# A change to a kernel

A Trainium2 kernel in raw Bass. Each change is traced through the code before it is run; then its result is given, and at the end why.

## The inputs

From the reference program:

~~~python
D_MODEL = 1024
BATCH = 1
SEQ = 256
DEPTH = 1
FOX_HEADS = 8
FOX_HEAD_DIM = 128
FOX_WIDTH = FOX_HEADS * FOX_HEAD_DIM
FOX_BLOCK = 128
GDN_HEADS = 8
GDN_HEAD_K = 128
GDN_HEAD_V = 128
GDN_K_WIDTH = GDN_HEADS * GDN_HEAD_K
GDN_V_WIDTH = GDN_HEADS * GDN_HEAD_V
GDN_CONV = 4
GDN_CONV_CH = 2 * GDN_K_WIDTH + GDN_V_WIDTH
GDN_CHUNK = 64
D_FF = 2816
FFN_CONV = 3
EPS = 1e-6
IN_SIZES = (FOX_WIDTH, FOX_WIDTH, FOX_WIDTH, FOX_HEADS,
            GDN_K_WIDTH, GDN_K_WIDTH, GDN_V_WIDTH, GDN_HEADS, GDN_HEADS, GDN_V_WIDTH,
            D_MODEL, D_MODEL)
D_IN = sum(IN_SIZES)
GRID_W = 64
NA_WIDTH = D_MODEL // 2
NA_HEADS = 8
NA_HEAD_DIM = NA_WIDTH // NA_HEADS
WIN_ROWS_MAX = 8
WIN_COLS = 16
POOL_WIDTH = D_MODEL - NA_WIDTH
POOL_WINDOWS = (2, 4, 8, 16)
POOL_GROUPS = len(POOL_WINDOWS)
POOL_GROUP_DIM = POOL_WIDTH // POOL_GROUPS
MIX_WIDTH = NA_WIDTH + POOL_WIDTH
IN_WIDTH = 3 * NA_WIDTH + POOL_WIDTH
D_FF_2 = -(-8 * D_MODEL // (3 * 256)) * 256
def setup_inputs(seed=0):
    out = dict(first_inputs(seed))
    for name, value in second_inputs(seed + 1).items():
        if name != "x":
            out[name + "_2"] = value
    return out
def setup_inputs(seed=0):
    import zlib
    import numpy as np
    out = dict(_drawn_inputs(seed))
    spreads = {}
    factors = {'gdn_norm': 2.929,
     'norm1_g_2': 4.546,
     'q_norm_g_2': 8.0,
     'k_norm_g_2': 8.0,
     'rpb_2': 19.992,
     'pool_scale_2': 5.232,
     'norm2_g_2': 12.524}
    for name, (base, spread) in spreads.items():
        noise = np.random.default_rng([zlib.crc32(name.encode()), seed]).standard_normal(out[name].shape)
        drawn = base * np.exp(spread * noise) if base else spread * noise
        out[name] = __import__('jax').numpy.asarray(drawn.astype(out[name].dtype))
    for name, factor in factors.items():
        out[name] = (out[name] * factor).astype(out[name].dtype)
    return out
~~~

## The kernel

This version passes the check below. Parts that the changes do not touch are left out, as marked.

~~~python
from contextlib import ExitStack
import numpy as np
import concourse.bass as bass
from concourse import mybir
F32 = mybir.dt.float32
F32R = mybir.dt.float32r
ALU = mybir.AluOpType
ACT = mybir.ActivationFunctionType
AX = mybir.AxisListType
P = 128
T = 256
TT = T // P
# ... lines 13 to 17 left out
FF = 2816
KF = FF // P
PW = 256
WIDE = 2 * PW
HALF = 4
# ... lines 23 to 42 left out
for _name, _n in (("norm_mix", KD), ("norm_ffn", KD), ("norm1", KD), ("norm2", KD), ("norm_final", KD), ("gconv", 24 * 4),
                  ("fconv", 2 * KF * 3), ("gdn_norm", 1), ("pool_scale", 4), ("qg", 1), ("kg", 1),
# ... lines 45 to 54 left out
N_CONSTS = _at
GK, GQ, GV = 1, 0, 2
CONV_ORDER = [("k", 2), ("z", 0), ("k", 3), ("q", 0), ("z", 0), ("q", 1), ("q", 2), ("z", 1),
              ("q", 3), ("v", 0), ("z", 1), ("v", 1), ("v", 2), ("v", 3)]
KINDS = {"k": GK, "q": GQ, "v": GV}
DOWN_ORDER = [(k, c) for k in range(0, KF - 6, HALF) for c in range(2)] + [(k, c) for c in range(2) for k in (16, 20)]
GROUPS = 4
DOWN2_ORDER = [(16, 0), (16, 1), (20, 0), (20, 1)]
BLOCKS = ("b11", "b12", "b21", "b22")
GROUP_ORDER = [(None, "b11", "b21", "b22", "t3", "t1", "t2", "t4"),
               (None, "b11", "b21", "b22", "t3", "t1", "t2", "t4"),
               ("b11", "b21", "b22", "t3", "t1", "t2", "t4"),
# ... lines 67 to 75 stand in the diff
def panels():
    out = []
    def add(product, x, fm, w, k0, kt, c0):
        out.append((product, x, "fm" if fm else "tm", w, k0, kt, c0, PW))
    def add_wide(product, x, w, k0, kt, c0, apart=PW):
        out.append((product, x, "wide", w, k0, kt, c0, apart))
    for k in (0, HALF):
        for j in range(2):
            add(("k", j), "mix", True, "w_in", k, HALF, C_GK + j * PW)
    for i, (kind, j) in enumerate(CONV_ORDER):
        c0 = {"k": C_GK, "q": C_GQ, "v": C_GV, "z": C_GZ}[kind]
        if kind == "z":
            add_wide((kind, j), "mix", "w_in", HALF * CONV_ORDER[:i].count((kind, j)), HALF, c0 + j * WIDE)
        else:
            out.append(((kind, j), "mix", "hl", "w_in", 0, KD, c0 + j * PW, PW))
    for j in range(2):
        for k in (0, HALF):
            add_wide(("fv", j), "mix", "w_in", k, HALF, C_FV + j * WIDE)
    for j in range(4):
        for kind, c0 in (("fq", C_FQ), ("fk", C_FK)):
            add((kind, j), "mix", True, "w_in", 0, KD, c0 + j * PW)
    for kind, x, w, c0 in (("gate_f", "mix", "w_in", C_GF), ("gate_g", "mix", "w_in", C_GG),
                           ("branch_f", "yf", "w_branch_fox", 0), ("branch_g", "yg", "w_branch_gdn", 0)):
        for c in range(2):
            for k in (0, HALF):
                add_wide((kind, c), x, w, k, HALF, c0 + c * WIDE)
    for k in (0, HALF):
        for c in range(2):
            add_wide(("out", c), "y", "w_out", k, HALF, c * WIDE)
    for k in (0, HALF):
        for s in range(2):
            add(("up", s, 0), "ffn", True, "w_up", k, HALF, s * FF)
    for j in range(1, KF // 2):
        for s in range(2):
            add(("up", s, j), "ffn", True, "w_up", 0, KD, s * FF + j * PW)
    for k, c in DOWN_ORDER:
        add_wide(("down", c), "act", "w_down", k, min(HALF, KF - k), c * WIDE)
    for kind, j, c in (("qk2", 0, 0), ("qk2", 1, 1), ("u2", 0, 6), ("v2", 0, 4)):
        for k in (0, HALF):
            add_wide((kind, j), "norm1", "w_in_2", k, HALF, c * PW, 2 * PW if kind == "qk2" else PW)
    for k in (4, 0):
        for c in range(2):
            add_wide(("out2", c), "pooled" if k else "na", "w_out_2", k, HALF, c * WIDE)
    for k in (0, HALF):
        for s, w in enumerate(("w_gate_2", "w_up_2")):
            out.append((("up2", s, 0), "norm2", "hl", w, k, HALF, 0, PW))
    for j in range(1, KF // 2):
        for s, w in enumerate(("w_gate_2", "w_up_2")):
            out.append((("up2", s, j), "norm2", "hl", w, 0, KD, j * PW, PW))
    for k, c in DOWN2_ORDER:
        add_wide(("down2", c), "act2", "w_down_2", k, min(HALF, KF - k), c * WIDE)
    return out
PLAN = panels()
HALVES = [(i, k, min(n, p[5] - k)) for i, p in enumerate(PLAN) for n in (2 if p[2] == "wide" else HALF,)
          for k in range(0, p[5], n)]
def with_blocks(halves):
    plain = [x for x in halves if PLAN[x[0]][0][0] != "down2"]
    down2 = iter(halves[len(plain):])
    return plain + [next(down2) if b is None else (None, g, b) for g, order in enumerate(GROUP_ORDER) for b in order] \
        + list(down2)
HALVES = with_blocks(HALVES)
BLOCK_AT = {(g, b): n + 1 for n, (i, g, b) in enumerate(HALVES) if i is None}
EARLY = (4, 5, 6)
LANDED = [16 * sum(1 + (PLAN[j][7] != PW) for j in range(i % 3, i + 1, 3) if j != 3 and j not in EARLY)
# ... lines 140 to 142 left out
END = {PLAN[i][0]: n + 1 for n, (i, _, _) in enumerate(HALVES) if i is not None}
LAST_HALF = {i: n for n, (i, _, _) in enumerate(HALVES) if i is not None}
FIRST_HALF = {p[0]: min(n for n, (i, _, _) in enumerate(HALVES) if i is not None and PLAN[i][0] == p[0]) for p in PLAN}
DOWN2_BANKS = [("down2", c, m) for c in range(2) for m in range(TT)] + [("p1",), ("p5",), ("p6",), ("p7",)]
TOUCHES = {key: [n + 1 for n, (i, _, b) in enumerate(HALVES)
# ... lines 148 to 150 left out
SEQ = [("k", 0), ("k", 1)] + [q for i, p in enumerate(CONV_ORDER) if p not in CONV_ORDER[i + 1:]
# ... lines 152 to 154 left out
CONV_AT = {COPY_AT[p]: c for c, p in enumerate(CONVS)}
Z_AT = {COPY_AT[p]: p[1] for p in SEQ if p[0] == "z"}
CONV_BOTH = [c for c, p in enumerate(CONVS) if p not in (("k", 0), ("k", 1))]
SQUARED = [c for c, p in enumerate(CONVS) if p[0] != "v"]
SQUARED_K = [c for c in SQUARED if CONVS[c][0] == "k"]
FOX_AT = {45 + 3 * hh: hh for hh in range(HEADS)}
UP_AT = {}
for _j in range(KF // 2):
    for _s in range(2):
        UP_AT.setdefault(END["up", _s, _j] if _j else END["up", 1, 0], []).append((_s, _j))
TAP_AT = {(END["up", s, j] + 2 if j else END["up", 1, 0] + 2 + s): (s, j) for s in range(2) for j in range(KF // 2)}
TAPS_END = END["up", 1, KF // 2 - 1] + 1
# ... lines 167 to 173 stand in the diff
        UP2_AT.setdefault(END["up2", _s, _j], []).append((_s, _j))
TAIL2_AT = {(END["up2", 1, j] + 1): j for j in range(KF // 2)}
RPB_AT = [END["up", 1, j] for j in (3, 4, 5, 6)]
MASK_AT = [END["up", 1, KF // 2 - 1] + 4 + i for i in range(HEADS)]
QK_AT = {END["qk2", j]: j for j in range(2)}
NA0 = END["qk2", 0] + 6
NA_AT = {NA0 + i: [i] for i in range(6)} | {END["v2", 0]: [6, 7], END["v2", 0] + 1: [8], END["v2", 0] + 2: [9],
                                             END["v2", 0] + 3: [10], END["v2", 0] + 4: [11, 12]}
VALUES_AT = {7: [0], 8: [1], 12: [2, 3]}
SCORES_AT = {0: [0, 1], 4: [2], 6: [3]}
POOL_AT = {3: 0, 4: 1, 5: 2, 6: 3}
GV_ABS, GV_BETA, GV_COEF, GV_LG, GV_ROW, GV_GC, GV_KDEC = 3, 4, 5, 23, 24, 26, 27
GA_EXP, GA_BETA, GA_COEF, GA_KDEC, GA_MINUS_EGC = 1, 2, 3, 4, 6
def build(nc, a, out, scratch_a, scratch_x, scratch_c, scratch_w):
    ctx = ExitStack()
    with ctx:
        def sem(name):
            return ctx.enter_context(nc.semaphore(name))
        BASE, UNIT = 16512, 8192
        def at(name, shape, unit, dt=F32, skip=0):
            return nc.alloc_sbuf_tensor_at(name, shape, dt, offset=BASE + int(unit * UNIT) + skip)[:]
        x_halves = at("x_halves", [P, 2, KD, T], 1, F32R)
        xhi, xlo = x_halves[:, 0], x_halves[:, 1]
        raw = [at(f"panel_raw{i}", [P, KD * PW], 3 + i) for i in range(3)]
        raw_early = [at(f"panel_raw_early{i}", [P, KD * PW], 21 + i) for i in range(len(EARLY))]
        whi = [at(f"panel_hi{i}", [P, HALF * PW], 6 + i / 2, F32R) for i in range(4)]
        wlo = [at(f"panel_lo{i}", [P, HALF * PW], 8 + i / 2, F32R) for i in range(4)]
# ... lines 201 to 235 left out
        acth = at("act_hi", [P, KF, T], 11, F32R)
        actl = at("act_lo", [P, KF, T], 13.75, F32R)
        ff_acc = [[at(f"ff_gate{i}", [P, 2, T], 10, skip=4096 * i),
                   at(f"ff_val{i}", [P, 2, T], 10, skip=4096 * i + 2048)] for i in range(2)]
        ff_raw = [at(f"ff_raw{i}", [P, 2, T], 17, skip=2048 * i) for i in range(3)]
        ff_tanh = [at(f"ff_tanh{i}", [P, 2, T], 18, skip=2048 * i) for i in range(4)]
        f2_tanh = [at(f"f2_tanh{i}", [P, 2, T], 17, skip=2048 * i) for i in range(4)]
        qk2 = at("qk2", [P, 2, TT, 2, PW], 17)
        v2, u2 = at("v2", [P, TT, NA_W], 18), at("u2", [P, TT, NA_W], 18.5)
        q2T = at("q2T", [P, 4, T], 19)
        k2T = at("k2T", [P, 4, T], 19.5)
        bias2 = at("bias2", [P, HEADS, TT, T], 20)
        band = at("band", [P, 4, TT, T], 22)
        wpool = at("wpool", [P, 4, P], 23)
        poolT = at("poolT", [P, 4, T], 23.25)
        gain_final = at("gain_final", [P, D], 19.5)
# ... lines 252 to 257 stand in the diff
        sum_u, sum_v, minus_w, p5_less_v = [at(f"block_sum{i}", [P, WIDE], 10, skip=2048 * i) for i in range(4)]
        mixh, mixl = at("mix_hi", [P, KD, T], 11, F32R), at("mix_lo", [P, KD, T], 12, F32R)
        na_p = [at(f"na_p{i}", [P, TT, T], 13, skip=2048 * i) for i in range(4)]
        na_pT = [at(f"na_pT{i}", [P, TT, T], 14, skip=2048 * i) for i in range(HEADS)]
        small_at = [BASE + 25 * UNIT]
        def small(name, shape, dt=F32, bytes_=4):
            n = bytes_
            for s in shape[1:]:
                n *= s
            t = nc.alloc_sbuf_tensor_at(name, shape, dt, offset=small_at[0])[:]
            small_at[0] += -(-n // 32) * 32
            return t
        norm_row = nc.alloc_sbuf_tensor_at("norm_row", [P, T], F32, offset=small_at[0])[:]
# ... lines 271 to 284 left out
        norm_junk = [at(f"norm_junk{m}", [P, WIDE], 10, skip=2048 * m) for m in range(2)]
        norm_gain = [at(f"norm_gained{i}", [P, TT, WIDE], 0, skip=4096 * i) for i in range(2)]
# ... lines 287 to 316 left out
        def col2(i):
            return slice(i * PW, (i + 1) * PW)
        def wide(i):
            return slice(i * WIDE, (i + 1) * WIDE)
# ... lines 321 to 327 left out
        def tile_of(t_, n_):
            return t_.rearrange("p (h t) d -> p h t d", t=2)[:, :, n_, :]
# ... lines 330 to 345 left out
        def fconv(s, j, c, back):
            w = PARAMS["fconv"][0] + (s * KF + 2 * j + c) * 3 + 2 - back
# ... lines 348 to 355 left out
        s_x = [[sem(f"x_landed{m}_{c}") for c in range(2)] for m in range(TT)]
# ... lines 357 to 362 left out
        s_hi, s_lo, s_half = sem("half_hi_split"), sem("half_lo_split"), sem("half_multiplied")
# ... lines 364 to 394 left out
        s_fox_exp, s_fox_rec, s_fox_norm = sem("fox_exp"), sem("fox_reciprocal"), sem("fox_normalised")
        s_yf_hi = sem("yf_hi")
        s_gate_f, s_gate_g, s_mixed, s_y_hi = (sem(n) for n in ("gate_f_affine", "gate_g_affine", "mixed", "y_hi"))
        s_h_in = sem("x_again_landed")
        s_rpb, s_band, s_wpool, s_gain = (sem(f"{n}_landed") for n in ("rpb", "band", "wpool", "gain_final"))
        s_rpb_masked = sem("rpb_masked")
        s_f_acc, s_f_taps, s_f_tanh, s_f_stt, s_f_mul, s_f_hi, s_f_lo = (
            sem(f"ffn_{n}") for n in ("copied", "taps", "tanh", "silu", "product", "hi", "lo"))
        s_n_sq, s_n_ss, s_n_ms, s_n_rs, s_n_tok = (sem(f"qk2_{n}") for n in ("squares", "sums", "means", "rsqrt",
                                                                            "normalised"))
        s_na_exp, s_na_rec, s_na_norm = (sem(f"na_{n}") for n in ("exp", "reciprocal", "normalised"))
        s_na_hi, s_pool_hi = sem("na_hi"), sem("pooled_hi")
# ... lines 407 to 413 stand in the diff
        banks = [ctx.enter_context(nc.psum_tensor(f"bank{i}", [P, 512], F32))[:, :] for i in range(8)]
        place, uses, fill, times = {}, [0] * 8, {}, [0] * 8
        rings = {"few": [0, 1], "conv": [4, 0, 1], "fox": [2, 3], "side": [4, 5, 6, 7], "gemm": [0, 1, 2, 3]}
        ring_at = dict.fromkeys(rings, 0)
        def bank_for(ring, key):
            n = rings[ring][ring_at[ring] % len(rings[ring])]
            ring_at[ring] += 1
            place[key] = (n, uses[n])
            uses[n] += 1
            return banks[n]
        def bank_of(key):
            return banks[place[key][0]]
# ... lines 426 to 440 left out
        def product(key):
            return s_half, END[key]
        def product_of(key, m):
            return product(key) if m else filled((*key, 0))
        def down2_done(c, m):
            n = TOUCHES["down2", c, m][-1]
            return (s_half, n) if m or HALVES[n - 1][0] is None else filled(("down2", c, 0))
# ... lines 448 to 465 left out
        def panel_view(flat, how, k0, kt):
            n = WIDE if how == "wide" else PW
            return flat[:, k0 * n:(k0 + kt) * n].rearrange("p (k c) -> p k c", c=n)
        def raw_view(i, k0, kt):
            buf = raw_early[EARLY.index(i)] if i in EARLY else raw[i % 3]
            return panel_view(buf, PLAN[i][2], k0 + (HALF if i == 3 else 0), kt)
# ... lines 472 to 475 left out
        def block_rows(g, b):
            r, c = int(b[1]) - 1, int(b[2]) - 1
            w = weights["w_down_2"][g * HALF * P:(g + 1) * HALF * P, wide(c)]
            return w.rearrange("(k r p) c -> r k p c", r=2, p=P)[r]
        def sum_rows(g, t_):
            return scratch_w[g, WEIGHT_SUMS.index(t_)].rearrange("(k p) c -> k p c", p=P)
        def block_source(g, b):
            return (block_rows(g, b) if b in BLOCKS else sum_rows(g, b)).rearrange("k p c -> p k c")
        def block_view(t_):
            return t_.rearrange("p (k c) -> p k c", c=WIDE)
# ... lines 486 to 495 left out
        X_OF = {"mix": (xhi, xlo), "ffn": (xhi, xlo), "norm1": (xhi, xlo), "norm2": (xhi, xlo), "yf": (yfh, yfl),
# ... lines 497 to 499 left out
        def x_ready(x, kx):
            j = kx // 2
            if x in ("mix", "ffn", "norm1", "norm2"):
# ... lines 503 to 509 left out
            if x == "act":
                return s_f_lo, j + 1
# ... lines 512 to 519 left out
        def tensor_program(e):
# ... lines 521 to 535 left out
            def block_product(n):
                _, g, b = HALVES[n - 1]
# ... lines 538 to 540 left out
                for k in range(2):
                    j = 2 * g + k
                    if b in ("b11", "b21", "t4"):
                        x_ready_for("act2", 2 * j)
                        tile, tokens = {"b11": (2 * j, 0), "b21": (2 * j + 1, 0), "t4": (2 * j + 1, 1)}[b]
                        xh, xl = (x_[:, tile, tokens * P:(tokens + 1) * P] for x_ in (acth, actl))
                    else:
# ... lines 548 to 550 left out
                        which = {"t1": SUM_1, "t2": SUM_2, "t3": SUM_3, "b22": SUM_4}[b]
                        xh, xl = (x_[:, j, which, :] for x_ in (act_sums_hi, act_sums_lo))
                    for m, (xx, ww) in enumerate(((xh, hi), (xl, hi), (xh, lo))):
                        i_ = mm(o, xx, ww[:, k, :], first and k == 0 and m == 0, last and k == 1 and m == 2)
                i_.then_inc(s_half, 1)
            def down2_product(n):
                i, k0, kt = HALVES[n - 1]
                (_, c), x, how, _, kp, _, _, _ = PLAN[i]
                hi, lo = (panel_view(w[(n - 1) % 4], how, 0, kt) for w in (whi, wlo))
                e.wait_ge(s_lo, n)
                for j in range(TT):
                    o, first, last = down2_bank(n, ("down2", c, j))
                    js = slice(j * P, (j + 1) * P)
                    for k in range(kt):
                        kx = kp + k0 + k
                        x_ready_for(x, kx)
                        for m, (xx, ww) in enumerate(((acth, hi), (actl, hi), (acth, lo))):
# ... lines 568 to 571 left out
                i_.then_inc(s_half, 1)
            def gemm(n):
                i, k0, kt = HALVES[n - 1]
                if n == END["up2", 1, KF // 2 - 1] + 1:
# ... lines 576 to 582 left out
                key, x, how, _, kp, _, _, _ = PLAN[i]
# ... lines 584 to 591 left out
                for j, ks, landed in [(j, ks, landed) for ks, landed in
                                      (((range(2), (s_lo_1st, 1)), (range(2, HALF), (s_lo, 1))) if n == 1 else
# ... lines 594 to 602 left out
                    for k in ks:
                        kx = kp + k0 + k
                        if x == "mix" and kx < HALF:
# ... lines 606 to 608 left out
                        elif (x, kx // 2) not in waited:
# ... lines 610 to 615 left out
                        for m, (xx, ww) in enumerate(((xh, hi), (xl, hi), (xh, lo))):
# ... lines 617 to 620 left out
                i_.then_inc(s_half, 1)
# ... lines 622 to 684 left out
            def gates_pe(stage):
                key = ("gates", stage)
# ... lines 687 to 689 left out
                if stage == 0:
# ... lines 691 to 694 left out
                if stage == 1:
# ... lines 696 to 699 left out
                if stage == 2:
# ... lines 701 to 705 left out
                if stage == 3:
# ... lines 707 to 761 left out
            def px_32(b):
# ... lines 763 to 767 left out
                for u in range(8):
                    for g in range(2):
                        r, to = of_64(g, 0), of_64(g, 1)
                        i_ = mm(bank[to, u], AT[r, 8 * b + u, to], X[r, 8 * b + u, 0:32])
                i_.then_inc(will_fill(key), 1)
            def xp_32(b):
# ... lines 774 to 778 left out
                for u in range(8):
                    for g in range(2):
                        r, to = of_64(g, 1), of_64(g, 0)
                        i_ = mm(bank[to, u], PX[1][r, 8 * b + u, 0:32], XT[r, 8 * b + u, r])
# ... lines 783 to 812 left out
            def four(name, b, terms):
# ... lines 814 to 817 left out
                for u in range(4):
                    ts = terms(4 * b + u)
                    for m, (l, r) in enumerate(ts):
# ... lines 821 to 825 left out
            def solve_first():
                for bb in range(2):
                    e.wait_ge(*emptied(("xp", 2, bb)))
                for c, (kind, _) in enumerate(CONVS):
# ... lines 830 to 894 left out
            def na_scores(pair):
# ... lines 896 to 902 left out
                for m in range(TT):
                    for p0, hh in zip((0, NA_DIM), heads):
# ... lines 905 to 932 left out
            def pool_mean(g):
# ... lines 934 to 941 left out
                for m, to in enumerate((slice(0, P + POOL_REACH), slice(P - POOL_REACH, T))):
                    i_ = mm(bank[:, to], u2[:, m, gs], band[:, g, m, to], m == 0, m == 1)
# ... lines 944 to 953 left out
            for _ in range(WARM_UP):
# ... lines 955 to 962 left out
            for n in range(1, STEPS + 1):
# ... lines 964 to 1027 left out
                for x, kind in (("ffn", "out"), ("norm1", "down"), ("norm2", "out2")):
# ... lines 1029 to 1052 left out
        def scalar_program(e):
            def copy(o, i_, scale=1.0):
                return e.activation(o, i_, ACT.Copy, scale=scale)
            def split(n):
# ... lines 1057 to 1059 left out
                if i is None:
                    g, b = k0, kt
                    e.wait_ge(*block_landed(g, b))
                    e.wait_ge(s_half, n - 4)
                    copy(whi[(n - 1) % 4], block_buffer(g, b)).then_inc(s_hi, 1)
                    return
                e.wait_ge(*raw_landed(i))
                if n > 4:
                    e.wait_ge(s_half, n - 4)
                how = PLAN[i][2]
                copy(panel_view(whi[(n - 1) % 4], how, 0, kt), raw_view(i, k0, kt)).then_inc(s_hi, 1)
            def row_squares(sums, src, order):
                if order > 1:
                    e.wait_ge(s_sq_act, order - 1)
                e.activation(norm_junk[0][:, 0:src.shape[-1]], src[:, 0, :], ACT.Square,
# ... lines 1075 to 1080 stand in the diff
                    i_ = copy(xhi[:, f, :], b3[:, k, :], gain[:, f:f + 1])
                i_.then_inc(s_xhi, 1)
            def row_factor(x):
                e.wait_ge(*filled(("row", x)))
                copy(norm_row, bank_of(("row", x))[:, 0:T]).then_inc(empties(("row", x)), 1)
            def tmp_free(m):
                if m >= 4:
                    p = SEQ[m - 4]
                    if p[0] == "z":
                        e.wait_ge(*emptied(p))
                    elif p[0] == "v":
                        e.wait_ge(*filled(("conv_turn", CONVS.index(p))))
# ... lines 1093 to 1108 left out
            def conv_copy(c):
# ... lines 1110 to 1112 left out
                e.wait_ge(*product(p))
# ... lines 1114 to 1199 left out
            def fox_exp(hh):
                nm, sums = fox_stats(hh)
                e.wait_ge(*emptied(("fox_s", hh)))
                for m, s in enumerate(FOX_PARTS):
# ... lines 1204 to 1214 left out
            def fox_project(kind, j):
                e.wait_ge(*product((kind, j)))
# ... lines 1217 to 1226 left out
            def ffn_copy(s, j):
                if j >= 2:
                    e.wait_ge(s_f_mul, j - 1)
                e.wait_ge(*emptied(("up", s, j)))
# ... lines 1231 to 1233 left out
            def ffn_tanh(j):
                if j >= 4:
                    e.wait_ge(s_f_lo, j - 3)
# ... lines 1237 to 1283 left out
            def ffn2_tanh(j):
                if j >= 4:
                    e.wait_ge(s_g_lo, j - 3)
                    e.wait_ge(s_sums, 3 * min(j - 3, 2 * GROUPS))
                e.wait_ge(s_g_row, j + 1)
                e.activation(f2_tanh[j % 4], ff_acc[j % 2][0], ACT.Tanh, scale=0.5).then_inc(s_g_tanh, 1)
            def ffn2_hi(j):
                e.wait_ge(s_g_mul, j + 1)
                copy(acth[:, 2 * j:2 * j + 2, :], f2_tanh[j % 4]).then_inc(s_g_hi, 1)
                if j < 2 * GROUPS:
# ... lines 1294 to 1308 left out
            for f in range(HALF):
# ... lines 1310 to 1318 left out
            for n in range(1, STEPS + 1):
# ... lines 1320 to 1439 left out
                for x, kind, gain, first in (("ffn", "out", "norm_ffn", 2), ("norm1", "down", "norm1", 4),
                                             ("norm2", "out2", "norm2", 8)):
                    for c in range(2):
                        if n == END[kind, c] + 1:
                            if x == "norm1" and c == 0:
# ... lines 1445 to 1448 left out
                            if x == "norm1" and c == 1:
                                e.wait_ge(s_gained[1], 1)
                                row_squares(row_sums[:, 1, 0, c:c + 1], norm_gain[c], first + 2 * c + 2)
                        if n == END[kind, c]:
                            e.wait_ge(*emptied((kind, c, 0)))
                            row_squares(row_sums[:, 0, 0, c:c + 1], h[:, :, wide(c)],
                                        first + (2 * c if x == "norm1" else c) + 1)
# ... lines 1456 to 1459 left out
                if n - 3 in TAIL_AT and TAIL_AT[n - 3] != KF // 2 - 2:
# ... lines 1461 to 1465 left out
                if n == END["up", 1, KF // 2 - 1]:
                    ffn_hi(KF // 2 - 2)
# ... lines 1468 to 1497 left out
            e.dma_start(out_rows[:, 1, 2 * PW:3 * PW], h[:, 1, 2 * PW:3 * PW]).then_inc(s_out, 16)
        def vector_program(e):
            def split(n):
                if n > STEPS:
                    return
                i, k0, kt = HALVES[n - 1]
                w = (n - 1) % 4
                e.wait_ge(s_hi, n)
                if i is None:
                    g, b = k0, kt
                    e.tensor_tensor(wlo[w], block_buffer(g, b), whi[w].bitcast(F32), ALU.subtract).then_inc(s_lo, 1)
                    return
# ... lines 1510 to 1515 stand in the diff
                e.tensor_tensor_reduce(norm_junk[1][:, 0:src.shape[-1]], src[:, 1, :], src[:, 1, :], 1.0, 0.0, ALU.mult,
                                       ALU.add, sums).then_inc(s_sq_dve, 1)
            def row_means(dst, sums, order, squares_done):
                e.wait_ge(s_sq_act, squares_done)
                e.wait_ge(s_sq_dve, squares_done)
                e.tensor_reduce(dst, sums, AX.X, ALU.add).then_inc(s_msum, 1)
                e.wait_ge(s_msum, order)
                e.tensor_scalar(rsq[:, 0:2], rsq[:, 0:2], 1.0 / D, EPS, ALU.mult, ALU.add).then_inc(s_mean, 1)
            def turn_x(x, j, gain, order):
                b3 = pairs(bank_of(("turn", x, j)))
                e.wait_ge(s_xhi, order)
                for k in range(2):
# ... lines 1528 to 1531 left out
            def conv_taps(c, backs):
                p = CONVS[c]
                acc, tmp = conv_acc[c % 4], conv_tmp[SEQ.index(p) % 4]
                for back in backs:
                    for f in range(2):
                        if back == 1 and c in CONV_BOTH:
                            e.wait_ge(s_conv_acc, CONV_BOTH.index(c) + 1)
                        elif back == 1:
# ... lines 1540 to 1556 left out
            def unit_squares(c):
# ... lines 1558 to 1563 left out
                for u in range(2, 4):
                    unit = tok_k[:, 4 * j + u, :]
                    i_ = e.tensor_tensor_reduce(squares[n % 3][:, u - 2, DH:2 * DH], unit, unit, 1.0, 0.0, ALU.mult,
# ... lines 1567 to 1713 left out
            def fox_bias(hh):
                nm, _ = fox_stats(hh)
# ... lines 1716 to 1720 left out
                for m, s in enumerate(FOX_PARTS):
# ... lines 1722 to 1724 left out
            def fox_normalise(hh):
                _, sums = fox_stats(hh)
# ... lines 1727 to 1730 left out
                for m, s in enumerate(FOX_PARTS):
# ... lines 1732 to 1763 left out
            def add_to_rows(c, m, what):
                return e.scalar_tensor_tensor(h[:, m, wide(c)], what, half_rsq[:, m:m + 1], h[:, m, wide(c)], ALU.mult,
                                              ALU.add)
            BLOCK_SUMS = 8
            def block_sums(n):
                if n == TOUCHES["p1",][-1] + 2:
                    e.wait_ge(s_half, n - 2)
                    e.wait_ge(s_half_rsq, 1)
                    add_to_rows(0, 0, bank_of(("p1",))).then_inc(s_block_sums, 1)
                if n == TOUCHES["p6",][-1]:
                    e.wait_ge(s_half, n)
# ... lines 1775 to 1787 left out
            def add_scaled_to_h(c):
                for m in range(TT):
                    e.wait_ge(*down2_done(c, m))
                    e.wait_ge(s_block_sums, BLOCK_SUMS)
                    if (c, m) == (1, 1):
                        to = h[:, 1, 2 * PW:3 * PW]
                        e.scalar_tensor_tensor(to, bank_of(("down2", 1, 1))[:, 0:PW], half_rsq[:, 1:2], to, ALU.mult,
                                               ALU.add).then_inc(s_last_half, 1)
                        to = h[:, 1, 3 * PW:4 * PW]
                        e.scalar_tensor_tensor(to, bank_of(("down2", 1, 1))[:, PW:2 * PW], half_rsq[:, 1:2], to, ALU.mult,
# ... lines 1798 to 1801 left out
            def ffn_scaled(s, j):
# ... lines 1803 to 1805 left out
                e.wait_ge(*product(("up", s, j)))
                e.tensor_tensor(ff_raw[q % 3], pairs(bank_of(("up", s, j))), row2, ALU.mult) \
                    .then_inc(empties(("up", s, j)), 1)
            def ffn_taps(s, j):
                q = 2 * j + s
                acc, raw_ = ff_acc[j % 2][s], ff_raw[q % 3]
                for back in (1, 2):
                    for c in range(2):
                        if back == 1:
                            e.wait_ge(s_f_acc, q + 1)
                        else:
                            e.wait_ge(s_f_taps, 4 * q + c + 1)
                        e.scalar_tensor_tensor(acc[:, c, back:], raw_[:, c, 0:T - back], fconv(s, j, c, back),
                                               acc[:, c, back:], ALU.mult, ALU.add).then_inc(s_f_taps, 1)
            def ffn_silu(j):
                th = ff_tanh[j % 4]
# ... lines 1822 to 1827 stand in the diff
            def mask_rpb(hh):
                rows = bias2[:, hh].rearrange("p t (r c) -> p (t r) c", c=GRID)
                e.tensor_tensor(rows, rows, C("window").unsqueeze(1).broadcast_to([P, TT * GRID_ROWS, GRID]), ALU.add) \
                    .then_inc(s_rpb_masked, 1)
            def qk_means(j):
                e.wait_ge(s_n_sq, j + 1)
                e.tensor_reduce(qk_sums(j).rearrange("p (t h) -> p t h", t=2), sq2.rearrange(
                    "p t s (h d) -> p t (s h) d", d=NA_DIM), AX.X, ALU.add).then_inc(s_n_ss, 1)
                e.wait_ge(s_n_ss, j + 1)
                e.tensor_scalar(qk_sums(j), qk_sums(j), 1.0 / NA_DIM, EPS, ALU.mult, ALU.add).then_inc(s_n_ms, 1)
            def qk_normalise(j):
                s4 = qk2[:, j].rearrange("p t s (h d) -> p (t s h) d", d=NA_DIM)
                e.wait_ge(s_n_rs, j + 1)
# ... lines 1841 to 1888 left out
            def ffn2_lo(j):
# ... lines 1890 to 1892 left out
                if j < 2 * GROUPS:
# ... lines 1894 to 1914 left out
            for f in range(HALF):
# ... lines 1916 to 1926 left out
            e.tensor_scalar(PR("fconv")[:, 0:KF * 3], PR("fconv")[:, 0:KF * 3], 0.5, None, ALU.mult)
            e.tensor_scalar(PR("gdn_norm"), PR("gdn_norm"), 0.5, None, ALU.mult)
            e.tensor_tensor(PR("norm1"), PR("norm1"), PR("norm_final"), ALU.mult)
            e.tensor_scalar(PR("qg"), PR("qg"), float(NA_DIM) ** -0.5, None, ALU.mult).then_inc(s_prm, 1)
            for n in range(1, STEPS + 1):
# ... lines 1932 to 2085 left out
                if n == 67:
                    for m, s in enumerate(UNIT_HALVES):
# ... lines 2088 to 2102 left out
                for x, kind, gain, first in (("ffn", "out", "norm_ffn", 2), ("norm1", "down", "norm1", 4),
                                             ("norm2", "out2", "norm2", 8)):
                    turn0 = {"ffn": 2, "norm1": 6, "norm2": 10}[x]
                    if n == END[kind, 0] and x == "ffn":
                        e.wait_ge(s_h_in, 16)
                    for c in range(2):
                        if n == END[kind, c] + 1:
                            if x == "norm1" and c == 0:
# ... lines 2111 to 2114 left out
                            if x == "norm1" and c == 1:
# ... lines 2116 to 2118 left out
                        if n == END[kind, c]:
# ... lines 2120 to 2124 left out
                            row_squares(row_sums[:, 0, 1, c:c + 1], h[:, :, wide(c)],
                                        first + (2 * c if x == "norm1" else c) + 1)
                    if n == END[kind, 1] + 1:
                        S = 2 if x == "norm1" else 1
                        row_means(rsq[:, 0:2 * S].rearrange("p (s m) -> p s m", s=S), row_sums[:, 0:S],
                                  *{"ffn": (2, 4), "norm1": (3, 8), "norm2": (4, 10)}[x])
                        if x == "norm1":
# ... lines 2132 to 2140 left out
                if n - 3 in TAIL_AT and TAIL_AT[n - 3] != KF // 2 - 2:
# ... lines 2142 to 2150 left out
                if n == END["up", 1, KF // 2 - 1]:
                    ffn_lo(KF // 2 - 2)
# ... lines 2153 to 2167 left out
                        na_bias(v + 1)
                    if v - 1 in POOL_AT:
                        pool_lo(POOL_AT[v - 1])
                    if v in POOL_AT:
                        pool_mean(POOL_AT[v])
                if n - 3 in TAIL2_AT:
                    ffn2_lo(TAIL2_AT[n - 3])
                if n - 1 in TAIL2_AT:
                    ffn2_silu(TAIL2_AT[n - 1])
                for s, j in UP2_AT.get(n, ()):
                    ffn2_scaled(s, j)
                if n == END["up2", 1, 0]:
# ... lines 2180 to 2185 stand in the diff
        def pool_program(e):
            def power(cols, n):
                return e.tensor_tensor(cols, cols, minus_half.broadcast_to([P, n]), ALU.pow)
            def mask_key_bias(hh):
                e.wait_ge(s_kb_in, 32 * (hh + 1))
                for s in (slice(0, P), slice(2 * P, 3 * P)):
                    i_ = e.tensor_tensor(key_bias[:, s], key_bias[:, s], C("causal"), ALU.add)
                i_.then_inc(s_kb, 1)
            def affine(kind, c, dst, s_done):
                for m in range(TT):
                    d = dst[:, m, wide(c)]
                    e.wait_ge(*emptied((kind, c, m)))
                    e.tensor_scalar(d, d, 0.5, 0.5, ALU.mult, ALU.add).then_inc(s_done, 1)
            def gained():
# ... lines 2200 to 2202 left out
                e.tensor_tensor(norm_gain[0], h[:, :, wide(0)],
                                gain_final[:, wide(0)].unsqueeze(1).broadcast_to([P, TT, WIDE]), ALU.mult) \
# ... lines 2205 to 2211 left out
                th = f2_tanh[j % 4]
                e.wait_ge(s_g_stt, j + 1)
                for m in range(2):
                    e.wait_ge(*emptied(("up2", 1, j, m)))
                e.tensor_tensor(th, th, ff_acc[j % 2][1], ALU.mult).then_inc(s_g_mul, 1)
            def act2_sums(j):
                x_, s_ = f2_tanh[j % 4].rearrange("p k (m t) -> p (k m) t", m=2), act_sums[j % 2]
                if j >= 2:
                    e.wait_ge(s_sums_lo, j - 1)
                e.wait_ge(s_g_mul, j + 1)
                e.tensor_tensor(s_[:, SUM_3:SUM_1 + 1, :], x_[:, 0:2, :], x_[:, 1:4:2, :], ALU.subtract).then_inc(s_sums, 1)
                e.wait_ge(s_sums, 3 * j + 1)
# ... lines 2224 to 2258 stand in the diff
                if n == 17:
                    e.wait_ge(s_k_ms, 2)
                    power(ss_k, 16).then_inc(s_k_rs, 1)
                if n == 68:
                    e.wait_ge(s_o_ms, 1)
                    power(st[:, 0:16], 16).then_inc(s_o_rs, 1)
                if n - 1 in FOX_AT and FOX_AT[n - 1] + 1 < HEADS:
                    mask_key_bias(FOX_AT[n - 1] + 1)
                for c in range(2):
                    if n == END["gate_f", c]:
                        affine("gate_f", c, gate_f, s_gate_f)
                    if n == END["gate_g", c]:
# ... lines 2271 to 2295 left out
                if n - 1 in TAIL2_AT:
                    j = TAIL2_AT[n - 1]
                    ffn2_mul(j)
                    if j < 2 * GROUPS:
                        act2_sums(j)
        def sync_program(e):
            def fetch(i):
                if i >= len(PLAN):
                    return
                _, _, how, w, k0, kt, c0, apart = PLAN[i]
                if i > 3 and i not in EARLY:
                    e.wait_ge(s_lo, LAST_HALF[BEFORE[i]] + 1)
                dst = raw_view(i, 0, kt)
                parts = 2 if apart != PW else 1
                n = dst.shape[-1] // parts
                for s in range(parts):
                    e.dma_start(dst[:, :, s * n:(s + 1) * n], w_rows(weights[w], k0, kt, c0 + s * apart, n)) \
# ... lines 2313 to 2319 stand in the diff
                e.dma_start(h[:, 0, wide(c)], x_rows[:, 0, wide(c)]).then_inc(s_x[0][c], 16)
            e.dma_start(cst[:, 0:P], a["constants"][:, 0:P]).then_inc(s_ident, 16)
            _, _, _, w, k0, _, c0, _ = PLAN[0]
            e.dma_start(raw_view(0, 0, 2), w_rows(weights[w], k0, 2, c0, PW)).then_inc(s_raw_1st, 16)
            e.dma_start(prm, a["params"]).then_inc(s_params, 16)
            e.dma_start(raw_view(0, 2, 2), w_rows(weights[w], k0 + 2, 2, c0, PW)).then_inc(raw_landed(0)[0], 16)
            for i in (1, 2):
                fetch(i)
            for i in (3, *EARLY, 7, 8):
                fetch(i)
            for n in range(1, STEPS + 1):
# ... lines 2331 to 2336 stand in the diff
                        fetch_block(q, g, b)
                    if 6 <= q < len(block_raw) and n == END["up2", 1, KF // 2 - 1] + 1:
                        e.wait_ge(*product(("up2", 1, KF // 2 - 1)))
                        fetch_block(q, g, b)
                    if q >= len(block_raw) and n + 3 == BLOCK_AT[BLOCK_SEQ[q - len(block_raw)]]:
                        e.wait_ge(s_lo, n + 3)
                        fetch_block(q, g, b)
                if n == 3:
                    e.dma_start(wsm[:, :, 0:HEADS], w_rows(weights["w_in"], 0, KD, C_FF, HEADS)).then_inc(s_small_f, 16)
                    e.dma_start(wsm[:, :, HEADS:SMALL], w_rows(weights["w_in"], 0, KD, C_GA, 2 * HEADS)) \
                        .then_inc(s_small_ab, 16)
                if n == 6:
                    e.dma_start(cst[:, P:], a["constants"][:, P:]).then_inc(s_consts, 16)
# ... lines 2350 to 2366 left out
                if n == 48:
# ... lines 2368 to 2370 left out
                    e.wait_ge(s_blkT, 1)
                    e.dma_start(scratch_x[1].rearrange("b u s t -> (b u) s t"), blkXT).then_inc(s_blk_back[1], 16)
                    e.wait_ge(s_x_zero, 2)
                    for m, mat in enumerate((X, XT)):
                        e.wait_ge(s_blk_back[m], 16)
                        for b in range(NBLK):
                            c0 = (b if m else b % 4) * BLOCK
                            e.dma_start(mat[b * BLOCK:(b + 1) * BLOCK, :, c0:c0 + BLOCK],
                                        scratch_x[m, b].rearrange("u s t -> s u t")).then_inc(s_inv_in[m], 16)
                if n == END["branch_g", 1]:
                    e.wait_ge(s_on, 2)
                    e.dma_start(h, x_rows).then_inc(s_h_in, 16)
# ... lines 2383 to 2388 stand in the diff
                    e.dma_start(band, a["bands"]).then_inc(s_band, 16)
                if n == RPB_AT[-1] + 8:
                    e.dma_start(wpool, a["w_pool_2"][0].rearrange("g c d -> c g d")).then_inc(s_wpool, 16)
                if n == END["up", 1, KF // 2 - 1]:
                    norm_final = a["norm_final"]
                    e.dma_start(gain_final, bass.AP(tensor=norm_final.tensor, offset=norm_final.offset,
                                                    ap=[[0, P], [1, D]])).then_inc(s_gain, 16)
            out_rows = out[0].rearrange("(t p) d -> p t d", p=P)
            for c, m in ((0, 0), (0, 1), (1, 0)):
                e.wait_ge(*emptied(("down2", c, m)))
                e.dma_start(out_rows[:, m, wide(c)], h[:, m, wide(c)]).then_inc(s_out, 16)
            e.wait_ge(*emptied(("down2", 1, 1)))
            e.dma_start(out_rows[:, 1, 3 * PW:4 * PW], h[:, 1, 3 * PW:4 * PW]).then_inc(s_out, 16)
# ... lines 2402 to 2424 left out
def _bands():
    t = np.arange(T)
    b = np.zeros((4, T, T), np.float32)
    for g, w in enumerate(POOL_WINDOWS):
# ... lines 2429 to 2434 left out
def kernel(**inputs):
# ... lines 2436 to 2442 left out
    for name, v in (("norm_mix", tiles(g("norm_mix")[0])), ("norm_ffn", tiles(g("norm_ffn")[0])),
                    ("norm1", tiles(g("norm1_g_2")[0])), ("norm2", tiles(g("norm2_g_2")[0])),
                    ("norm_final", tiles(g("norm_final"))),
                    ("gconv", g("gdn_conv_w")[0].reshape(4, 24, P).transpose(2, 1, 0).reshape(P, 96)),
                    ("fconv", g("ffn_conv_w")[0].reshape(3, 2 * KF, P).transpose(2, 1, 0).reshape(P, 2 * KF * 3)),
# ... lines 2448 to 2459 left out
    for name, v in feed.items():
# ... lines 2461 to 2466 left out
    sw = nc.dram_tensor("weight_sums", (GROUPS, len(WEIGHT_SUMS), PW, WIDE), F32).ap()
# ... lines 2468 to 2470 left out
~~~

## The check

Each version is built for the chip and then run in the instruction-level simulator with its race detector on. The run must end, and the outputs must be finite and agree with the reference within bounds. A version can fail by a data race, a semaphore race, a deadlock, NaN or inf, wrong values, a read of memory that it has not written, or a refusal by the build. The simulator fills memory that was never written with NaN and refuses most reads of bytes that still belong to an earlier tile.

## Change 1, to the kernel above

~~~diff
--- before.py
+++ after.py
@@ -67,9 +67,8 @@
                ("b11", "b21", "b22", "t3", "t1", "t2", "t4", None, None, None, None)]
 BLOCK_SEQ = [(g, b) for g, order in enumerate(GROUP_ORDER) for b in order if b]
 WEIGHT_SUMS = ("t1", "t3", "t2", "t4")
-SUM_ROUNDS = (2, 5, 7, 8)
-SUM_ORDER = [(g + i, r) for g in range(0, GROUPS, 2) for r in range(len(SUM_ROUNDS)) for i in range(2)]
-SUM_STEPS = [*range(12, 93, 8), *range(142, 175, 8)]
+SUM_KEPT_IN = {"t1": "b11", "t3": "b12", "t2": "b22", "t4": "b21"}
+SUM_OTHER = {"t1": "b12", "t3": "b22", "t2": "b11", "t4": "b22"}
 BLOCK_BANK = {"b11": ("p1",), "b21": ("down2", 0, 0), "b22": ("down2", 1, 0), "t4": ("down2", 0, 1), "t1": ("p5",),
               "t2": ("p6",), "t3": ("p7",)}
 SUM_3, SUM_1, SUM_2, SUM_4 = range(4)
@@ -167,7 +166,10 @@
 TAP_AT[TAPS_END] = TAP_AT.pop(TAPS_END + 1)
 TAIL_AT = {n: j for n, (s, j) in TAP_AT.items() if s == 1}
 BLOCKS_FROM = END["up2", 1, 4]
-SUMS_AT = dict(zip(SUM_STEPS, SUM_ORDER))
+SUM_LOADS = [END["v", 3] + 35, END["v", 3] + 37, END["up", 1, KF // 2 - 1] + 1, 146][:GROUPS]
+SUM_ADDS = [[76, 78, 80, 82], [84, 86, 88, 90], [145, 146, 147, 148], [150, 151, 152, 153]][:GROUPS]
+SUM_ADD_AT = {n: (g, t) for g, steps in enumerate(SUM_ADDS) for n, t in zip(steps, WEIGHT_SUMS)}
+SUM_ADDED = {gt: i + 1 for i, (_, gt) in enumerate(sorted(SUM_ADD_AT.items()))}
 UP2_AT = {}
 for _j in range(KF // 2):
     for _s in range(2):
@@ -252,6 +254,9 @@
         sq2 = at("sq2", [P, TT, 2, PW], 23.5)
         block_at = (22, 22.5, 23, 23.5, 0, 0.5, 1, 1.5, 2, 2.5)
         block_raw = [at(f"block{i}", [P, HALF * PW], unit) for i, unit in enumerate(block_at)]
+        sum_at = [(15, 15.5, 16, 16.5), (19, 19.5, 20, 20.5), (1, 1.5, 2, 2.5), (17, 17.5, 18, 18.5)]
+        sum_blocks = [{b: at(f"sum_{b}_{g}", [P, HALF * PW], unit) for b, unit in zip(BLOCKS, sum_at[g])}
+                      for g in range(GROUPS)]
         act_sums = [at(f"act_sums{i}", [P, 4, P], 16.5, skip=2048 * i) for i in range(2)]
         act_sums_hi = at("act_sums_hi", [P, 2 * GROUPS, 4, P], 18, F32R)
         act_sums_lo = at("act_sums_lo", [P, 2 * GROUPS, 4, P], 20, F32R)
@@ -407,7 +412,7 @@
         s_g_tanh, s_g_stt, s_g_mul, s_g_hi, s_g_lo = (sem(f"ffn2_{n}") for n in ("tanh", "silu", "product", "hi", "lo"))
         s_g_low, s_g_row, s_half_rsq = sem("ffn2_low_copied"), sem("ffn2_gate_scaled"), sem("half_row_rms")
         s_block = [sem(f"blocks_landed{i}") for i in range(len(block_at) // 2)]
-        s_weight_sums = [sem(f"weight_sums_written{i}") for i in range(2)]
+        s_sum_in, s_sum_added, s_sum_out = sem("sum_blocks_landed"), sem("weight_sums_added"), sem("weight_sums_written")
         s_sums, s_sums_hi, s_sums_lo = sem("act_sums"), sem("act_sums_hi"), sem("act_sums_lo")
         s_u_copied, s_block_sums = sem("p1_copied"), sem("block_sums")
         s_out, s_last_half = sem("output_written"), sem("first_half_of_last_output")
@@ -1075,6 +1080,8 @@
                              accum_out=sums).then_inc(s_sq_act, 1)
             def turn_x(x, j, gain):
                 b3 = pairs(bank_of(("turn", x, j)))
+                if (x, j) == ("norm1", 0):
+                    e.wait_ge(s_sum_out, 64 * GROUPS)
                 e.wait_ge(*filled(("turn", x, j)))
                 for k in range(2):
                     f = 2 * j + k
@@ -1510,6 +1517,12 @@
                 hi, lo = (panel_view(x[w], PLAN[i][2], 0, kt) for x in (whi, wlo))
                 e.tensor_tensor(lo, raw_view(i, k0, kt), hi.bitcast(F32),
                                 ALU.subtract).then_inc(s_lo, 1)
+            def add_blocks(g, t_):
+                to, other = sum_blocks[g][SUM_KEPT_IN[t_]], sum_blocks[g][SUM_OTHER[t_]]
+                e.wait_ge(s_sum_in, 64 * (2 if g < 2 else g + 1))
+                if t_ in ("t2", "t4"):
+                    e.wait_ge(s_sum_added, SUM_ADDED[g, {"t2": "t1", "t4": "t2"}[t_]])
+                e.tensor_tensor(to, to, other, ALU.add).then_inc(s_sum_added, 1)
             def row_squares(sums, src, order):
                 if order > 1:
                     e.wait_ge(s_sq_dve, order - 1)
@@ -1822,6 +1835,8 @@
                 e.wait_ge(s_f_tanh, j + 1)
                 e.scalar_tensor_tensor(th, th, 1.0, ff_acc[j % 2][0], ALU.add, ALU.mult).then_inc(s_f_stt, 1)
             def ffn_lo(j):
+                if j == 5:
+                    e.wait_ge(s_sum_out, 128)
                 e.wait_ge(s_f_hi, j + 1)
                 e.tensor_tensor(actl[:, 2 * j:2 * j + 2, :], ff_tanh[j % 4], acth[:, 2 * j:2 * j + 2, :].bitcast(F32),
                                 ALU.subtract).then_inc(s_f_lo, 1)
@@ -2180,6 +2195,8 @@
                     e.wait_ge(s_rms, 5)
                     e.tensor_scalar(half_rsq, rsq[:, 0:2], 0.5, None, ALU.mult).then_inc(s_half_rsq, 1)
                 block_sums(n)
+                if n in SUM_ADD_AT:
+                    add_blocks(*SUM_ADD_AT[n])
                 for c in range(2):
                     if n == END["down2", c]:
                         add_scaled_to_h(c)
@@ -2224,35 +2241,11 @@
                 e.tensor_tensor(s_[:, SUM_2, :], s_[:, SUM_1, :], x_[:, 0, :], ALU.subtract).then_inc(s_sums, 1)
                 e.wait_ge(s_sums, 3 * j + 2)
                 e.tensor_tensor(s_[:, SUM_4, :], x_[:, 2, :], s_[:, SUM_2, :], ALU.add).then_inc(s_sums, 1)
-            def copied(g, t_, b):
-                e.dma_start(sum_rows(g, t_), block_rows(g, b)).then_inc(s_weight_sums[g % 2], 16)
-            def added(g, t_, what):
-                e.dma_start(sum_rows(g, t_), what, accum_op=ALU.add, max_dma_last_dim=4 * WIDE) \
-                    .then_inc(s_weight_sums[g % 2], 16)
-            def weight_sums(n, g, stage):
-                e.wait_ge(s_half, n)
-                done = SUM_ROUNDS[-1] * (g // 2) + (SUM_ROUNDS[stage - 1] if stage else 0)
-                if done:
-                    e.wait_ge(s_weight_sums[g % 2], 16 * done)
-                if stage == 0:
-                    copied(g, "t1", "b11")
-                    copied(g, "t3", "b12")
-                if stage == 1:
-                    added(g, "t1", block_rows(g, "b12"))
-                    added(g, "t3", block_rows(g, "b22"))
-                    copied(g, "t2", "b22")
-                if stage == 2:
-                    added(g, "t2", sum_rows(g, "t1"))
-                    copied(g, "t4", "b21")
-                if stage == 3:
-                    added(g, "t4", sum_rows(g, "t2"))
             e.memset(minus_half, -0.5).then_inc(s_minus_half, 1)
             e.wait_ge(s_minus_half, 1)
             e.wait_ge(s_mean, 1)
             power(rsq[:, 0:2], 2).then_inc(s_rms, 1)
             for n in range(1, STEPS + 1):
-                if n in SUMS_AT:
-                    weight_sums(n, *SUMS_AT[n])
                 if n == 27:
                     e.wait_ge(s_consts, 16)
                     mask_key_bias(0)
@@ -2313,7 +2306,7 @@
                         .then_inc(raw_landed(i)[0], 16)
             def fetch_block(q, g, b):
                 if b not in BLOCKS:
-                    e.wait_ge(s_weight_sums[g % 2], 16 * SUM_ROUNDS[-1] * GROUPS // 2)
+                    e.wait_ge(s_sum_out, 64 * GROUPS)
                 e.dma_start(block_view(block_raw[q % len(block_raw)]), block_source(g, b)).then_inc(block_sem(q), 16)
             x_rows = a["x"][0].rearrange("(t p) d -> p t d", p=P)
             for c in range(2):
@@ -2331,6 +2324,22 @@
                 for i in range(9, len(PLAN)):
                     if LAST_HALF[BEFORE[i]] + 1 == n + 3:
                         fetch(i)
+                for g in range(GROUPS):
+                    if n == SUM_LOADS[g]:
+                        if g < 2:
+                            e.wait_ge(s_half, 66)
+                        elif g == 2:
+                            e.wait_ge(*product(("up", 1, KF // 2 - 1)))
+                        else:
+                            e.wait_ge(s_f_lo, KF // 2)
+                            e.wait_ge(s_sum_added, SUM_ADDED[2, "t1"])
+                        for b in BLOCKS:
+                            e.dma_start(block_view(sum_blocks[g][b]), block_source(g, b)).then_inc(s_sum_in, 16)
+                    if n == SUM_ADDS[g][-1] + 1:
+                        e.wait_ge(s_sum_added, SUM_ADDED[g, "t4"])
+                        for t_ in WEIGHT_SUMS:
+                            e.dma_start(sum_rows(g, t_).rearrange("k p c -> p k c"),
+                                        block_view(sum_blocks[g][SUM_KEPT_IN[t_]])).then_inc(s_sum_out, 16)
                 for q, (g, b) in enumerate(BLOCK_SEQ):
                     if q < 6 and n == BLOCKS_FROM + 2 * q:
                         e.wait_ge(*emptied(("out2", 1, 1)))
@@ -2383,6 +2392,7 @@
                 if n in RPB_AT:
                     r = RPB_AT.index(n)
                     e.wait_ge(*product(("out", 1)))
+                    e.wait_ge(s_sum_out, 128)
                     e.dma_start(bias2[GRID * (r % 2):GRID * (r % 2) + GRID, :, r // 2, :],
                                 a["rpb_skew"][:, :, (3 - r) * GRID:(3 - r) * GRID + T]).then_inc(s_rpb, 16)
                 if n == RPB_AT[-1] + 4:
~~~

### Trace

1. Hunks in diff order.
- Constants: `SUM_ROUNDS`, `SUM_ORDER`, `SUM_STEPS` go; `SUM_KEPT_IN` and `SUM_OTHER` name the in-place target and the second operand.
- Schedule: `SUM_LOADS`, `SUM_ADDS`, `SUM_ADD_AT`, `SUM_ADDED` replace `SUMS_AT`.
- Buffers: `sum_blocks[g]`, four [128, 1024] fp32 tiles per group, at units 15-17, 19-21, 1-3, 17-19.
- Semaphores: `s_sum_in`, `s_sum_added`, `s_sum_out` replace the pair `s_weight_sums`.
- Scalar `turn_x`: waits 256 on `s_sum_out` before norm1 tile pair 0.
- Vector: `add_blocks`, a wait in `ffn_lo(5)`, and a call after `block_sums(n)`.
- Pool: the accumulating DMAs and their `s_half` waits go.
- Sync: `fetch_block` waits 256; loads and stores of sums are added; rpb loads wait 128.

2. Step numbers. A wide panel gives kt/2 halves, any other kt/4. Products k take 1-4, `CONV_ORDER` has 14 entries of two, so `END["v", 3]` = 32. fv ends at 40, fq/fk at 56, gates and branches at 88, out at 96 (out,0 at 94). up j=0 ends at 100 and `END["up",1,j]` = 100+4j, so j=10 gives 140. down,0 ends at 159, down,1 at 162. qk2, u2 and v2 end at 178, out2 at 186, up2 at 230. Loads are at 67, 69, 141, 146. Stores follow the last adds: 83, 91, 149, 154. `RPB_AT` is 112, 116, 120, 124. Every listed step is inside the loops.

3. Are the sums the same? Formerly t1=b11+b12, t3=b12+b22, t2=b22+t1, t4=b21+t2. Now t1 is put in b11, t3 in b12, t2 in b22 from b11 (already t1), t4 in b21 from b22 (already t2). The order is t1, t3, t2, t4, so t1 reads b12 before t3 overwrites it, and t3 reads b22 before t2 does. Values agree, and `sum_rows` indexes `WEIGHT_SUMS` in its unchanged order.

4. Vector hazards. `SUM_ADDED` is 1..4 for group 0, 5..8, 9..12, 13..16. t2 waits for t1's count and t4 for t2's, so both reads of a fresh result have a semaphore. That matters, because the Trainium skill's page VectorE: DVE Perf Modes says the drain does not make a same-engine read-after-write safe. The remaining pairs (t1 reads b12, t3 writes it; t3 reads b22, t2 writes it) are write-after-read on one strict FIFO. By that page an unheld successor may start earlier, but inputs are streamed in issue order and at least one other step lies between in groups 0 and 1. In group 2 the adds are at adjacent steps 145-148. Likely the later instruction's first write still follows its own reads, which follow the earlier one's, but no wait orders the pair. Operands are fp32 SBUF, all starting at partition 0, with output exactly on in0: legal.

5. Shapes. `block_rows` splits 512 rows as k=2, r=2, p=128 and picks r, giving [2,128,512]; `block_source` makes it [128,2,512]. `block_view` of 1024 columns is [128,2,512]. The store uses `sum_rows(g, t_).rearrange("k p c -> p k c")`, also [128,2,512]. All DMAs are fp32 to fp32 from sync, with no cast and no accumulate. These close.

6. `s_sum_in`. Four DMAs of 16 give 64 per group. Groups 0 and 1 may be in flight together; would 64 for group 0 be filled by group 1? `64 * (2 if g < 2 else g + 1)` asks for 128 in both, i.e. everything issued. Group 2 asks 192. Group 3's loads at 146 first wait `SUM_ADDED[2, "t1"]` = 9, which itself follows 192. Group 3 asks 256. No count can be met by a foreign increment.

7. `s_sum_out`. 128 is groups 0 and 1. Could group 2's stores help meet it? Sync waits 128 at step 112, before issuing group 2's stores at 149. Those stores also wait for adds that vector makes after `ffn_lo(5)`. 256 is the full total in `turn_x` and `fetch_block`. Closed.

8. Group 0, units 15-17. `actl` starts at 13.75; pair j is 2048 bytes, so pair 5 begins at 13.75+1.25 = 15. `ffn_lo(5)` is exactly the first overlapping write and waits 128; later pairs follow on vector. `act_sums` (16.5) and `na_pT` (14-16) are much later. `acth` ends at 13.75.

9. Group 1, units 19-21. `bias2` is 20-22 and its DMA waits 128. `gain_final` at 19.5 is issued at step 140 on the same sync program after that wait. `q2T` and `k2T` come after norm1, later still. What lived in 15-17 and 19-21 before step 67, and whether any branch or y buffer stands there during 67-96, is in left-out lines; the loads wait only `s_half` 66. Nothing printed puts a live tile there.

10. Group 2, units 1-3, is `x_halves`. Its last ffn reader is up,1,10; the load waits `product(("up", 1, KF // 2 - 1))`, s_half 140. The next writer is norm1 `turn_x`: scalar's pair 0 waits 256, other pairs follow, and vector's xlo writes wait `s_xhi`. `norm_gain` is at 0-1 and does not touch.

11. Group 3, units 17-19: `ff_raw` and `ff_tanh`. Tail j=10 is at 141 in `TAIL_AT`, so `ffn_lo(10)` runs at 144. `s_f_lo` >= 11 means the last `ff_tanh` read is complete; scalar's hi read precedes it through `s_f_hi`, and the taps that read `ff_raw` are earlier on vector. The next tenants, qk2 at 17 and v2/u2 at 18, are filled from products that read norm1 x, hence after the 256 wait.

12. Deadlock? Sync 83 and 91 need vector 82 and 90, both before sync 112 and before `ffn_lo(5)` at vector 125. Sync 141 needs s_half 140. Sync 146 needs vector 144 and 145; vector 145 needs only sync 141; vector 150 needs sync 146. Could sync standing at 149 for vector 148 starve the panels? The fetch at step n reuses a buffer whose last half is n+3, and for two-half panels serves halves from about n+8, so halves near 151 were fetched before 149. At 154 sync needs vector 153; the panel starting at half 157 was fetched at step 149 and fetches precede the sum block in a step. Scalar's 256 wait falls near 160, after its splits for vector 153. No cycle.

13. Removed Pool work. Its `s_half` waits go with it; the printed Pool instructions have their own waits (`s_consts`, `s_kb_in`, `s_k_ms`, `s_o_ms`, `emptied`). The scratch is now read after the full 256. The kernel uses one more semaphore net; the Trainium skill gives 256 per core and the total cannot be formed.

14. Weighing. No printed line gives a fault: counts are full totals, each new region is guarded against its next writer, and the arithmetic is kept. The riskiest new access is the load of groups 0 and 1 at steps 67 and 69 into 15-17 and 19-21, whose earlier tenants are unseen; towards later tenants it is closed by `e.wait_ge(s_sum_out, 128)` in `ffn_lo` and before rpb. If the forecast fails, a data race there comes first. The forecast is a pass.

Verdict before the run: it passes the check (chance of passing: 76 in 100).

### Result

The version passed the check. It also gave the right result on a Trainium2 chip.

## Why change 1 passed

A near version failed with a semaphore race:

~~~text
SemaphoreRace: DVE (I-8763) waits for semaphore $244 sum_blocks_landed >= 192, which can be met by SP (I-9872) (incremented it to 144), SP (I-9873) (incremented it to 160), SP (I-9874) (incremented it to 176), SP (I-9875) (incremented it to 192) and also by SP (I-9881) (incremented it to 208), SP (I-9882) (incremented it to 224), SP (I-9883) (incremented it to 240), SP (I-9884) (incremented it to 256): on hardware the wait may pass after either.
~~~

From that version to this one:

~~~diff
--- before.py
+++ after.py
@@ -167,6 +167,6 @@
 TAIL_AT = {n: j for n, (s, j) in TAP_AT.items() if s == 1}
 BLOCKS_FROM = END["up2", 1, 4]
-SUM_LOADS = [END["v", 3] + 35, END["v", 3] + 37, END["up", 1, KF // 2 - 1] + 1, TAPS_END + 4][:GROUPS]
-SUM_ADDS = [[76, 78, 80, 82], [84, 86, 88, 90], [146, 148, 150, 152], [147, 149, 151, 153]][:GROUPS]
+SUM_LOADS = [END["v", 3] + 35, END["v", 3] + 37, END["up", 1, KF // 2 - 1] + 1, 146][:GROUPS]
+SUM_ADDS = [[76, 78, 80, 82], [84, 86, 88, 90], [145, 146, 147, 148], [150, 151, 152, 153]][:GROUPS]
 SUM_ADD_AT = {n: (g, t) for g, steps in enumerate(SUM_ADDS) for n, t in zip(steps, WEIGHT_SUMS)}
 SUM_ADDED = {gt: i + 1 for i, (_, gt) in enumerate(sorted(SUM_ADD_AT.items()))}
@@ -2333,4 +2333,5 @@
                         else:
                             e.wait_ge(s_f_lo, KF // 2)
+                            e.wait_ge(s_sum_added, SUM_ADDED[2, "t1"])
                         for b in BLOCKS:
                             e.dma_start(block_view(sum_blocks[g][b]), block_source(g, b)).then_inc(s_sum_in, 16)
~~~

The easiest place to break is the shared count `s_sum_in`. The completion increments of two DMAs in flight together are not ordered against each other, and the Trainium skill's DMA page warns that transfers in flight on one semaphore can fill each other's counts. Groups 0 and 1 avoid this because both ask for 128, the total of the eight DMAs issued. Group 2 asks for 192, so the increments of group 3's four DMAs must be ordered after that wait or after the increments that it counts. The line that ensures it is `e.wait_ge(s_sum_added, SUM_ADDED[2, "t1"])`, value 9: that add increments only after vector passed 192. Group 3 then asks for 256, the full total.

The near version lacked that line. It issued group 3's loads at `TAPS_END + 4` = 145, waiting only for `s_f_lo` at 11, while group 2's first add stood at 146. The message names this: `sum_blocks_landed >= 192` could be met by SP (I-9872) to (I-9875) or by SP (I-9881) to (I-9884). Moving group 2's adds to 145-148 and the load to 146 lets vector reach the t1 add early and keeps the new wait free of a cycle, since vector's add at 145 needs nothing from sync after step 141. The deciding rule comes from the message and agrees with the DMA page.

The trace in hindsight. The forecast was right. Step 6 decided it: 128 for both early groups, 192 for group 2, 9 on `s_sum_added` before group 3's loads, then 256. That is the place where the near version failed. Step 9 left the earlier tenants of units 15-17 and 19-21 to left-out lines; the pass settles that doubt for the simulator, and the chip run gave the right result. Step 4's argument for the overwrites of b12 and b22 without a semaphore rested on engine order; the run raised nothing there. Step 12's place for scalar's 256 wait, "near 160", rested partly on left-out lines; the run ended without deadlock. Step 14 named groups 0 and 1 as the riskiest access, while the near version broke on group 3's loads.

To carry over. When batches of DMAs share one counting semaphore, check that each increment that a wait does not count is ordered either after that wait or after the increments that it counts.
